# A change to a kernel

A Trainium2 kernel in Tile. Each change is traced through the code before it is run; then its result is given, and at the end why.

## The reference

~~~python
import math
import jax, jax.numpy as jnp
from jax import lax
import numpy as np
D_MODEL = 1024
BATCH = 1
SEQ = 2048
DEPTH = 1
MIX_WIDTH = D_MODEL
GLA_WIDTH = MIX_WIDTH // 2
GLA_HEADS = 4
GLA_DV = GLA_WIDTH // GLA_HEADS
GLA_DK = GLA_DV // 2
GLA_KEY_WIDTH = GLA_HEADS * GLA_DK
GATE_RANK = 16
GATE_TAU = 16.0
CHUNK = 64
FNET_WIDTH = MIX_WIDTH - GLA_WIDTH
FNET_GROUPS = 4
FNET_GDIM = FNET_WIDTH // FNET_GROUPS
LN_EPS = 1e-5
RMS_EPS = 1e-6
DEEPNORM_ALPHA = (2.0 * DEPTH) ** 0.25
DEEPNORM_BETA = (8.0 * DEPTH) ** -0.25
_SPLITS = [GLA_KEY_WIDTH,
           GLA_KEY_WIDTH,
           GLA_WIDTH,
           GATE_RANK,
           GATE_RANK,
           GLA_WIDTH,
           FNET_WIDTH,
           FNET_WIDTH]
IN_WIDTH = sum(_SPLITS)
_OFFSETS = list(np.cumsum(_SPLITS)[:-1])
kernel_name = "hybrid_gla_fnet_deepnorm_encoder"
def _gla_chunked(q, k, v, log_a):
    B, S, H, DK = q.shape
    DV = v.shape[-1]
    n = S // CHUNK
    def to_chunks(t):
        return t.reshape(B, n, CHUNK, H, t.shape[-1]).transpose(1, 0, 3, 2, 4)
    qc, kc, vc, gc = (to_chunks(t) for t in (q, k, v, log_a))
    bc = jnp.cumsum(gc, axis=3)
    mask = jnp.tril(jnp.ones((CHUNK, CHUNK), dtype=bool))[:, :, None]
    def step(state, inp):
        qi, ki, vi, bi = inp
        b_last = bi[:, :, -1:, :]
        diff = bi[:, :, :, None, :] - bi[:, :, None, :, :]
        decay = jnp.exp(jnp.where(mask, diff, -jnp.inf))
        scores = jnp.einsum('bhid,bhjd,bhijd->bhij', qi, ki, decay)
        o = (jnp.einsum('bhij,bhjv->bhiv', scores, vi)
             + jnp.einsum('bhid,bhdv->bhiv', qi * jnp.exp(bi), state))
        k_dec = ki * jnp.exp(b_last - bi)
        state = (jnp.exp(b_last)[:, :, 0, :, None] * state
                 + jnp.einsum('bhjd,bhjv->bhdv', k_dec, vi))
        return state, o
    state0 = jnp.zeros((B, H, DK, DV), jnp.float32)
    _, o = lax.scan(step, state0, (qc, kc, vc, bc))
    return o.transpose(1, 0, 3, 2, 4).reshape(B, S, H, DV)
def _layernorm(x, g, b):
    xf = x.astype(jnp.float32)
    mu = jnp.mean(xf, axis=-1, keepdims=True)
    var = jnp.mean(jnp.square(xf - mu), axis=-1, keepdims=True)
    y = (xf - mu) * lax.rsqrt(var + LN_EPS) * g.astype(jnp.float32) + b.astype(jnp.float32)
    return y.astype(x.dtype)
def setup_inputs(seed: int = 0) -> dict:
    key = jax.random.key(seed)
    ks = jax.random.split(key, 12)
    x = jax.random.normal(ks[0], (BATCH, SEQ, D_MODEL), jnp.float32)
    w_in = jax.random.normal(ks[1], (DEPTH, D_MODEL, IN_WIDTH), jnp.float32) * D_MODEL ** -0.5
    v0, v1 = 2 * GLA_KEY_WIDTH, 2 * GLA_KEY_WIDTH + GLA_WIDTH
    w_in = w_in.at[:, :, v0:v1].multiply(DEEPNORM_BETA)
    w_gate_up_fwd = jax.random.normal(ks[2], (DEPTH, GATE_RANK, GLA_KEY_WIDTH), jnp.float32) * GATE_RANK ** -0.5
    b_gate_fwd = jax.random.normal(ks[3], (DEPTH, GLA_KEY_WIDTH), jnp.float32) * 0.1
    w_gate_up_bwd = jax.random.normal(ks[4], (DEPTH, GATE_RANK, GLA_KEY_WIDTH), jnp.float32) * GATE_RANK ** -0.5
    b_gate_bwd = jax.random.normal(ks[5], (DEPTH, GLA_KEY_WIDTH), jnp.float32) * 0.1
    gla_norm_g = 1.0 + 0.02 * jax.random.normal(ks[6], (DEPTH, GLA_WIDTH), jnp.float32)
    w_fnet = jax.random.normal(ks[7], (DEPTH, FNET_GROUPS, FNET_GDIM, FNET_GDIM), jnp.float32) * FNET_GDIM ** -0.5
    w_out = jax.random.normal(ks[8], (DEPTH, MIX_WIDTH, D_MODEL), jnp.float32) * (MIX_WIDTH ** -0.5 * DEEPNORM_BETA)
    ln_g = 1.0 + 0.02 * jax.random.normal(ks[9], (DEPTH, D_MODEL), jnp.float32)
    ln_b = 0.02 * jax.random.normal(ks[10], (DEPTH, D_MODEL), jnp.float32)
    return {"x": x, "w_in": w_in, "w_gate_up_fwd": w_gate_up_fwd, "b_gate_fwd": b_gate_fwd,
            "w_gate_up_bwd": w_gate_up_bwd, "b_gate_bwd": b_gate_bwd, "gla_norm_g": gla_norm_g,
            "w_fnet": w_fnet, "w_out": w_out, "ln_g": ln_g, "ln_b": ln_b}
def reference(x, w_in, w_gate_up_fwd, b_gate_fwd, w_gate_up_bwd, b_gate_bwd, gla_norm_g,
              w_fnet, w_out, ln_g, ln_b):
    B, S, _ = x.shape
    f32 = jnp.float32
    for l in range(DEPTH):
        proj = jnp.einsum('bsd,de->bse', x, w_in[l])
        q, k, v, gf_lr, gb_lr, z_gla, u, z_fnet = jnp.split(proj, _OFFSETS, axis=-1)
        qh = (q.astype(f32) * (GLA_DK ** -0.5)).reshape(B, S, GLA_HEADS, GLA_DK)
        kh = k.astype(f32).reshape(B, S, GLA_HEADS, GLA_DK)
        vh = v.astype(f32).reshape(B, S, GLA_HEADS, GLA_DV)
        log_af = jax.nn.log_sigmoid(
            jnp.einsum('bsr,rk->bsk', gf_lr.astype(f32), w_gate_up_fwd[l].astype(f32))
            + b_gate_fwd[l].astype(f32)) / GATE_TAU
        log_ab = jax.nn.log_sigmoid(
            jnp.einsum('bsr,rk->bsk', gb_lr.astype(f32), w_gate_up_bwd[l].astype(f32))
            + b_gate_bwd[l].astype(f32)) / GATE_TAU
        log_af = log_af.reshape(B, S, GLA_HEADS, GLA_DK)
        log_ab = log_ab.reshape(B, S, GLA_HEADS, GLA_DK)
        o_fwd = _gla_chunked(qh, kh, vh, log_af)
        flip = lambda t: jnp.flip(t, axis=1)
        o_bwd = flip(_gla_chunked(flip(qh), flip(kh), flip(vh), flip(log_ab)))
        o = o_fwd + o_bwd
        o = o * lax.rsqrt(jnp.mean(jnp.square(o), axis=-1, keepdims=True) + RMS_EPS)
        o = o.reshape(B, S, GLA_WIDTH) * gla_norm_g[l].astype(f32)
        y_gla = o * jax.nn.silu(z_gla.astype(f32))
        ug = u.astype(f32).reshape(B, S, FNET_GROUPS, FNET_GDIM)
        uf = jnp.fft.fft2(ug, axes=(1, 3), norm='ortho').real.astype(f32)
        uf = jnp.einsum('bsgc,gcd->bsgd', uf, w_fnet[l].astype(f32)).reshape(B, S, FNET_WIDTH)
        y_fnet = uf * jax.nn.silu(z_fnet.astype(f32))
        mix = jnp.concatenate([y_gla, y_fnet], axis=-1).astype(x.dtype)
        y = jnp.einsum('bse,ed->bsd', mix, w_out[l])
        x = _layernorm(DEEPNORM_ALPHA * x + y, ln_g[l], ln_b[l])
    return x
_drawn_inputs = setup_inputs
def setup_inputs(seed=0):
    import zlib
    import numpy as np
    out = dict(_drawn_inputs(seed))
    spreads = {}
    factors = {'w_gate_up_fwd': 4.062,
     'b_gate_fwd': 8.0,
     'w_gate_up_bwd': 3.977,
     'b_gate_bwd': 8.0,
     'gla_norm_g': 8.0,
     'ln_g': 2.85,
     'ln_b': 2.921}
    for name, (base, spread) in spreads.items():
        noise = np.random.default_rng([zlib.crc32(name.encode()), seed]).standard_normal(out[name].shape)
        drawn = base * np.exp(spread * noise) if base else spread * noise
        out[name] = __import__('jax').numpy.asarray(drawn.astype(out[name].dtype))
    for name, factor in factors.items():
        out[name] = (out[name] * factor).astype(out[name].dtype)
    return out
~~~

## The kernel

This version passes the check below. Parts that the changes do not touch are left out, as marked.

~~~python
import math
from contextlib import ExitStack
import numpy as np
import concourse.bass as bass
import concourse.tile as tile
from concourse import mybir
F32 = mybir.dt.float32
F32R = mybir.dt.float32r
BF16 = mybir.dt.bfloat16
U8 = mybir.dt.uint8
I32 = mybir.dt.int32
AF = mybir.ActivationFunctionType
ALU = mybir.AluOpType
PSUM = bass.MemoryType.PSUM
DRAM = bass.MemoryType.DRAM
P = 128
SEQ = 2048
DM = 1024
KB = DM // P
BLK = 256
NBLK = SEQ // BLK
NCH = SEQ // P
H = 4
TAU = 16.0
ALPHA = 2.0 ** 0.25
LN_EPS = 1e-5
RMS_EPS64 = 64e-6
MID = 63
LIMIT = 28.0
CAP = math.exp(LIMIT + 1.0)
def f32(ap):
    return ap.bitcast(F32)
class Kern:
    def __init__(self, tc, ctx, a):
        self.tc, self.nc, self.ctx, self.a = tc, tc.nc, ctx, a
    def pool(self, name, bufs=1, space=None, ctx=None):
        kw = {} if space is None else {"space": space}
        return (ctx or self.ctx).enter_context(self.tc.tile_pool(name=name, bufs=bufs, **kw))
    def split(self, hi, lo, src, lo_eng=None, hi_eng=None):
        nc = self.nc
        if hi_eng is None:
            nc.scalar.copy(out=hi, in_=src)
        else:
            hi_eng.tensor_copy(out=hi, in_=src)
        (lo_eng or nc.vector).tensor_tensor(out=lo, in0=src, in1=f32(hi), op=ALU.subtract)
    def load_w(self, tag, src, nkb, cols, eng=None):
        nc = self.nc
        w = self.wpool.tile([P, 2, nkb, cols], F32R, name=tag + "_w", tag=tag)
        for k in range(nkb):
            for c in range(0, cols, 512):
                cs = slice(c, c + 512)
                raw = self.xpool.tile([P, 512], F32, name="wraw", tag="wraw", bufs=4)
                nc.sync.dma_start(out=raw, in_=src[:, k, cs])
                self.split(w[:, 0, k, cs], w[:, 1, k, cs], raw, eng, eng)
        return w
    def load_first(self):
        nc, a = self.nc, self.a
        w = self.wpool.tile([P, 2, KB, 512], F32R, name="wA_w", tag="wA")
        halves = []
        for hf in range(2):
            xr = self.xpool.tile([P, 4, BLK], F32, name="xraw", tag="xraw", bufs=2)
            t = self.xpool.tile([P, 2, 4, BLK], F32R, name="xhl", tag="xhl", bufs=4)
            halves.append(t)
            for k in range(4):
                kb = 4 * hf + k
                nc.sync.dma_start(out=xr[:, k], in_=a["xt"][0, :, kb, :])
                wr = self.xpool.tile([P, 512], F32, name="wraw", tag="wraw", bufs=4)
                nc.sync.dma_start(out=wr, in_=a["w_u"][:, kb, :])
                self.split(t[:, 0, k], t[:, 1, k], xr[:, k])
                self.split(w[:, 0, kb], w[:, 1, kb], wr)
        return halves, w
    def load_x(self, b, lo_eng=None):
        nc = self.nc
        halves = []
        for hf in range(2):
            raw = self.xpool.tile([P, 4, BLK], F32, name="xraw", tag="xraw", bufs=2)
            nc.sync.dma_start(out=raw, in_=self.a["xt"][b, :, 4 * hf:4 * hf + 4, :])
            t = self.xpool.tile([P, 2, 4, BLK], F32R, name="xhl", tag="xhl", bufs=4)
            self.split(t[:, 0], t[:, 1], raw, lo_eng)
            halves.append(t)
        return halves
    def proj_t(self, ps, xh, w, c0):
        for k in range(KB):
            x = xh[k // 4]
            for i, (s, m) in enumerate(((0, 0), (0, 1), (1, 0))):
                self.nc.tensor.matmul(ps, w[:, s, k, c0:c0 + P], x[:, m, k % 4, :],
                                      start=(k == 0 and i == 0), stop=(k == KB - 1 and i == 2))
    def proj_n(self, ps, xh, w, t, c0, cols, ks=range(KB)):
        for k in ks:
            x = xh[k // 4]
            for i, (s, m) in enumerate(((0, 0), (0, 1), (1, 0))):
                self.nc.tensor.matmul(ps, x[:, s, k % 4, t * P:(t + 1) * P], w[:, m, k, c0:c0 + cols],
                                      start=(k == 0 and i == 0), stop=(k == KB - 1 and i == 2))
    def ps(self, tag, shape, bufs):
        return self.psum.tile(shape, F32, name=tag, tag=tag, bufs=bufs)
    def mm(self, shape):
        return self.ps("mm", shape, 4)
    def pa(self, shape):
        return self.ps("pa", shape, 2)
    def pg(self, shape):
        return self.ps("pg", shape, 2)
    def run(self):
        nc, a = self.nc, self.a
        self.const = self.pool("const")
        self.dram = self.pool("scr", space=DRAM)
        self.psum = self.pool("psum", space=PSUM)
        d = self.dram
        self.u_d = [d.tile([P, 512], F32, name=f"u_d{n}") for n in range(NCH)]
        self.zf_d = [d.tile([P, 4, BLK], F32, name=f"zf_d{b}") for b in range(NBLK)]
        self.zg_d = [d.tile([P, 4, BLK], F32, name=f"zg_d{b}") for b in range(NBLK)]
        self.mf_d = d.tile([P, 4, SEQ], F32, name="mf_d")
        self.q_d = [d.tile([P, 4, BLK], F32, name=f"q_d{b}") for b in range(NBLK)]
        self.oi_d = [d.tile([P, 2, 512], F32, name=f"oi_d{b}") for b in range(NBLK)]
        with ExitStack() as ctx:
            self.open_main(ctx)
            with ExitStack() as fctx:
                self.fpool = self.pool("pf", ctx=fctx)
                self.phase1()
                self.phase2()
            self.phase3()
            self.phase4()
        self.general()
    def open_main(self, ctx):
        self.mctx = ctx
        self.wpool = self.pool("wts", ctx=ctx)
        self.xpool = self.pool("xs", ctx=ctx)
    def phase1(self):
        nc, a = self.nc, self.a
        with ExitStack() as ctx:
            st = self.pool("p1", ctx=ctx)
            x0, wu = self.load_first()
            self.gn = self.const.tile([P, 4], F32, name="gn")
            nc.sync.dma_start(out=self.gn, in_=a["gn"])
            wz = self.load_w("wB", a["w_zf"], KB, 512)
            for b in range(NBLK):
                xh = x0 if b == 0 else self.load_x(b)
                pu = [self.mm([P, 512]) for _ in range(2)]
                if b == 0:
                    for k in range(KB):
                        for t in range(2):
                            self.proj_n(pu[t], xh, wu, t, 0, 512, (k,))
                for t in range(2):
                    ps = pu[t]
                    if b > 0:
                        self.proj_n(ps, xh, wu, t, 0, 512)
                    us = st.tile([P, 512], F32, name="us", tag="us", bufs=3)
                    nc.vector.tensor_copy(out=us, in_=ps)
                    nc.sync.dma_start(out=self.u_d[2 * b + t], in_=us)
                zs = st.tile([P, 4, BLK], F32, name="zs", tag="zs", bufs=2)
                for c in range(4):
                    ps = self.mm([P, BLK])
                    self.proj_t(ps, xh, wz, c * P)
                    nc.scalar.activation(out=zs[:, c], in_=ps, func=AF.Silu)
                nc.sync.dma_start(out=self.zf_d[b], in_=zs)
                if b == 3:
                    self.wzg = self.load_w("wC", a["w_zg"], KB, 512)
                if b == 5:
                    ident = self.ident = self.const.tile([P, P], F32, name="ident")
                    nc.sync.dma_start(out=ident, in_=a["ident"])
                    mf = self.mf = self.const.tile([P, P], F32, name="mf")
                    nc.sync.dma_start(out=mf, in_=a["maskf"])
                    mb = self.mb = self.const.tile([P, 512], U8, name="mb")
                    nc.vector.tensor_scalar(out=mb.rearrange("p (h i) -> p h i", h=4),
                                            in0=mf.rearrange("p (o i) -> p o i", o=1).broadcast_to([P, 4, P]),
                                            scalar1=0.0, scalar2=None, op0=ALU.is_equal)
                    wgr = self.xpool.tile([97, 512], F32, name="wgr", tag="wraw", bufs=4)
                    wg = self.wg = self.const.tile([98, 512], F32R, name="wg")
                    wgl = self.xpool.tile([97, 512], F32R, name="wgl", tag="wraw", bufs=4)
                    nc.sync.dma_start(out=wgr, in_=a["wg"])
                    nc.scalar.copy(out=wg[0:97], in_=wgr)
                    nc.vector.tensor_tensor(out=wgl, in0=wgr, in1=f32(wg[0:97]), op=ALU.subtract)
                    nc.vector.tensor_copy(out=wg[64:96], in_=f32(wgl[64:96]))
                    wlo_d = self.dram.tile([1, 512], F32, name="wlo_d")
                    nc.sync.dma_start(out=wlo_d, in_=f32(wgl[96:97]))
                    nc.sync.dma_start(out=f32(wg[97:98]), in_=wlo_d)
                if b == 4:
                    cs = self.xpool.tile([P, 2, P], F32, name="cs", tag="wraw", bufs=4)
                    nc.sync.dma_start(out=cs, in_=a["cs"])
                    wf = self.xpool.tile([P, 512], F32, name="wf", tag="wraw", bufs=4)
                    nc.sync.dma_start(out=wf, in_=a["wf"])
                    wcs = self.wcs = self.fpool.tile([P, 2, 2, 512], F32R, name="wcs")
                    for i in range(2):
                        ps = self.pa([P, 512])
                        nc.tensor.matmul(ps, cs[:, i], wf, start=True, stop=True)
                        self.split(wcs[:, i, 0], wcs[:, i, 1], ps)
    def phase2(self):
        nc, a = self.nc, self.a
        with ExitStack() as ctx:
            fp = self.pool("p2", ctx=ctx)
            et = self.wpool.tile([P, 2, 9, 384], F32R, name="et", tag="wB")
            for k in range(9):
                raw = self.xpool.tile([P, 384], F32, name="eraw", tag="wraw", bufs=4)
                nc.sync.dma_start(out=raw, in_=a["etab"][:, k])
                self.split(et[:, 0, k], et[:, 1, k], raw)
            wcs = self.wcs
            def zg_block(b):
                xh = self.load_x(b, nc.gpsimd)
                for c in range(4):
                    zs = fp.tile([P, BLK], F32, name="zs2", tag="zs2", bufs=4)
                    ps = self.mm([P, BLK])
                    self.proj_t(ps, xh, self.wzg, c * P)
                    self.last_silu = nc.scalar.activation(out=zs, in_=ps, func=AF.Silu)
                    nc.scalar.activation(out=zs, in_=zs, func=AF.Copy, scale=self.gn[:, c:c + 1])
                    nc.sync.dma_start(out=self.zg_d[b][:, c], in_=zs)
                    yield
            fw = self.wpool.tile([P, 56, P], F32, name="fw", tag="wA")
            def fft(g, out):
                V = nc.vector
# ... lines 209 to 220 left out
                def stt(out, x, s, y, op=ALU.add):
                    V.scalar_tensor_tensor(out=out, in0=x, scalar=float(s), in1=y, op0=ALU.mult, op1=op)
                def tt(out, x, y, op):
                    V.tensor_tensor(out=out, in0=x, in1=y, op=op)
                ADD, SUB = ALU.add, ALU.subtract
                e, o = eo[:, 0:8], eo[:, 8:16]
                F, D = tm[:, 0:4], tm[:, 4:8]
                tt(F, e[:, 0:4], e[:, 4:8], ADD)
                tt(D, e[:, 0:4], e[:, 4:8], SUB)
                BR = lambda k: bb[:, k]
                BI = lambda k: bb[:, 8 + k]
# ... lines 232 to 243 left out
                A = tm[:, 0:3]
                B = tm[:, 3:6]
# ... lines 246 to 267 left out
                for i, (lo, st) in enumerate(((1, 1), (3, 1), (5, 1), (0, 7))):
                    t = fp.tile([P, 2, 4, P], F32R, name="bhl", tag="bhl", bufs=4)
# ... lines 270 to 277 left out
            def stage2(g, bt, ks):
                yhl = fp.tile([P, 2, 2, 256], F32R, name="yhl", tag="yhl", bufs=2)
# ... lines 280 to 296 left out
            def mixdown(g, ks, yhl, yv):
# ... lines 298 to 314 left out
                qs = fp.tile([P, 2, P], F32, name="qs", tag="qs")
# ... lines 316 to 320 left out
            def gate_f(g, yf):
                for b in range(NBLK):
                    zf = fp.tile([P, BLK], F32, name="zfl", tag="zfl", bufs=3)
                    nc.sync.dma_start(out=zf, in_=self.zf_d[b][:, g, :])
                    yb = yf[:, b * BLK:(b + 1) * BLK]
                    nc.gpsimd.tensor_tensor(out=yb, in0=yb, in1=zf, op=ALU.mult)
                    if b % 2:
                        bs = slice((b - 1) * BLK, (b + 1) * BLK)
                        nc.sync.dma_start(out=self.mf_d[:, g, bs], in_=yf[:, bs])
            def fnet_pe():
# ... lines 331 to 336 left out
                for g in range(4):
                    nb = []
                    nf = fft(g + 1, nb) if g < 3 else iter(())
                    yf = fp.tile([P, SEQ], F32, name="yf", tag="yf", bufs=2)
# ... lines 341 to 357 left out
            def zg_all():
                for b in range(NBLK):
                    yield from zg_block(b)
            ga, gb = zg_all(), fnet_pe()
            def wvg_load():
                w = self.wvg = self.wpool.tile([P, 2, KB, 544], F32R, name="wA_w", tag="wA")
                raws = []
                for k in range(KB + 4):
                    if k < KB:
                        raw = self.xpool.tile([P, 512], F32, name="wraw", tag="wraw", bufs=4)
                        nc.sync.dma_start(out=raw, in_=a["w_vg"][:, k, 0:512])
                        raws.append((raw, w[:, 0, k, 0:512], w[:, 1, k, 0:512]))
                    elif k == KB:
                        raw = self.xpool.tile([P, KB, 32], F32, name="wraw", tag="wraw", bufs=4)
# ... lines 372 to 392 left out
    def phase3(self):
        nc, a = self.nc, self.a
        V = nc.vector
        S = self.wpool.tile([P, NCH, 512], F32, name="S", tag="wC")
        self.S = S
        nc.gpsimd.memset(S[0:64, 0, :], 0.0)
        nc.gpsimd.memset(S[64:128, NCH - 1, :], 0.0)
        cmid = self.const.tile([P, NCH, 4], F32, name="cmid")
        cend = self.const.tile([P, NCH, 4], F32, name="cend")
        cst = self.const.tile([P, NCH, 4], F32, name="cst")
        alpha = self.const.tile([P, NCH, 4], F32, name="alpha")
# ... lines 404 to 410 left out
        with ExitStack() as ctx:
            gp = self.pool("p3", ctx=ctx)
            rst = gp.tile([P, 2, 512], BF16, name="rst")
# ... lines 414 to 417 left out
            one = gp.tile([P, 1], F32, name="one")
            nc.vector.memset(one, 1.0)
            def gate_evac(pg_, t, rn):
                sl = pg_[:, 240:272]
                nc.scalar.copy(out=rn[:, t, 0:32].bitcast(F32R), in_=sl)
                V.tensor_copy(out=rn[:, t, 64:96], in_=rn[:, t, 0:32])
                V.tensor_tensor(out=rn[:, t, 32:64].bitcast(F32R), in0=sl, in1=rn[:, t, 0:32], op=ALU.subtract)
            state = {}
            def pw_part(xh, t, blk):
                pw = self.mm([P, 272])
                self.proj_n(pw, xh, wvg, t, 272, 272)
                v = gp.tile([P, 512], F32, name="v", tag="v", bufs=4)
                blk["v"].append(v)
                gate_evac(pw, t, blk["rn"])
                nc.scalar.copy(out=v[:, 272:512], in_=pw[:, 0:240])
            def pv_part(xh, t, blk):
                pv = self.mm([P, 272])
                self.proj_n(pv, xh, wvg, t, 0, 272)
                nc.scalar.copy(out=blk["v"][t][:, 0:272], in_=pv)
            def gates(b, blk):
                rn = blk["rn"]
                tp = self.pg([P, 2, P])
                R = gp.tile([98, BLK], F32R, name="R", tag="R", bufs=1)
# ... lines 441 to 444 left out
                g = gp.tile([P, 4, BLK], F32, name="g", tag="g", bufs=2)
                zs = []
                for i in range(2):
                    z = self.pg([P, 2, BLK])
                    for h in range(2):
                        hh = 2 * i + h
                        nc.tensor.matmul(z[:, h], wg[:, hh * P:(hh + 1) * P], R, start=True, stop=True)
                    gi = g[:, 2 * i:2 * i + 2]
                    nc.scalar.activation(out=gi, in_=z, func=AF.Abs)
                    with self.tc.issue_after(self.preload.ins):
                        nc.scalar.activation(out=gi, in_=gi, func=AF.Exp, scale=-1.0)
                    nc.scalar.activation(out=gi, in_=gi, func=AF.Ln, bias=one, scale=1.0)
                    V.scalar_tensor_tensor(out=gi, in0=z, scalar=0.0, in1=gi, op0=ALU.min, op1=ALU.subtract)
                c = gp.tile([P, 4, BLK], F32, name="c", tag="c", bufs=2)
                g2 = g.rearrange("p h t -> p (h t)")
                c2 = c.rearrange("p h t -> p (h t)")
                r2 = rst.rearrange("p t s -> p (t s)")
                V.tensor_tensor_scan(out=c2[0:64], data0=r2[0:64], data1=g2[0:64], initial=0.0,
                                     op0=ALU.mult, op1=ALU.add)
                V.tensor_tensor_scan(out=c2[64:128, ::-1], data0=r2[64:128, ::-1], data1=g2[64:128, ::-1], initial=0.0,
                                     op0=ALU.mult, op1=ALU.add)
                c8 = c.rearrange("p h (t j) -> p (h t) j", j=P)
                g8 = g.rearrange("p h (t j) -> p (h t) j", j=P)
                V.tensor_tensor(out=g8, in0=c8, in1=c8[:, :, MID:MID + 1].broadcast_to([P, 8, P]), op=ALU.subtract)
                cv = c.rearrange("p h (t j) -> p t h j", j=P)
                gv = g.rearrange("p h (t j) -> p t h j", j=P)
                cs_ = slice(2 * b, 2 * b + 2)
                V.tensor_copy(out=cmid[:, cs_], in_=cv[:, :, :, MID])
                V.tensor_copy(out=cend[0:64, cs_], in_=gv[0:64, :, :, P - 1])
                V.tensor_copy(out=cend[64:128, cs_], in_=gv[64:128, :, :, 0])
                V.tensor_copy(out=cst[0:64, cs_], in_=gv[0:64, :, :, 0])
                V.tensor_copy(out=cst[64:128, cs_], in_=gv[64:128, :, :, P - 1])
                eq = c
                nc.scalar.activation(out=eq, in_=g, func=AF.Exp, scale=1.0 / TAU)
                nc.scalar.activation(out=g, in_=g, func=AF.Exp, scale=-1.0 / TAU)
                blk["eq"], blk["ek"] = eq, g
            def scaled(o, e, ps):
                for par in range(2):
                    for dr in range(2):
                        ds = slice(64 * dr, 64 * dr + 64)
                        V.scalar_tensor_tensor(out=o[ds, par::2], in0=e[ds, par::2], scalar=CAP,
                                               in1=ps[64 * par:64 * par + 64], op0=ALU.min, op1=ALU.mult)
                return o
            def qk(xh, c0):
                ps = self.mm([P, 2, BLK])
                for i in range(2):
                    self.proj_t(ps[:, i], xh, wqk, c0 + i * P)
                return ps
            def gla_a(b, t, blk):
                q, k = blk["q"], blk["k"]
                ts_ = slice(t * P, (t + 1) * P)
                af = self.pa([P, 4, P])
                ab = self.pa([P, 4, P])
                for h in range(4):
                    nc.tensor.matmul(af[:, h], k[0:64, h, ts_], q[0:64, h, ts_], start=True, stop=True)
                for h in range(4):
                    nc.tensor.matmul(ab[:, h], k[64:128, h, ts_], q[64:128, h, ts_], start=True, stop=True)
                kt = self.pg([P, 4, P])
                for h in range(4):
                    nc.tensor.transpose(kt[:, h], k[:, h, ts_], ident)
                at = gp.tile([P, 4, P], F32, name="at", tag="at", bufs=2)
                V.tensor_tensor(out=at, in0=af, in1=mf.rearrange("p (o i) -> p o i", o=1).broadcast_to([P, 4, P]), op=ALU.mult)
                V.copy_predicated(at.rearrange("p h i -> p (h i)"), mb, ab.rearrange("p h i -> p (h i)"))
                ks = gp.tile([P, 4, P], F32, name="ks", tag="ks", bufs=2)
                nc.scalar.copy(out=ks, in_=kt)
                blk["at"], blk["ks"] = at, ks
            def gla_b(b, t, blk):
                n = 2 * b + t
                at, ks, v = blk["at"], blk["ks"], blk["v"][t]
                up = self.pg([P, 512])
                for h in range(4):
                    nc.tensor.matmul(up[:, h * P:(h + 1) * P], ks[:, h], v[:, h * P:(h + 1) * P], start=True, stop=True)
                if n + 1 < NCH:
                    nc.scalar.copy(out=S[0:64, n + 1], in_=up[0:64])
                if n > 0:
                    nc.scalar.copy(out=S[64:128, n - 1], in_=up[64:128])
                op = self.pg([P, 512])
                for h in range(4):
                    nc.tensor.matmul(op[:, h * P:(h + 1) * P], v[:, h * P:(h + 1) * P], at[:, h], start=True, stop=True)
                nc.scalar.copy(out=blk["oi"][:, t], in_=op)
                if t == 1 and b < NBLK - 1:
                    nc.sync.dma_start(out=self.oi_d[b], in_=blk["oi"])
            def alphas(b):
                n0, n1 = 2 * b, 2 * b + 1
                lo = max(n0 - 1, 0)
                tf = gp.tile([P, 2, 4], F32, name="tf", tag="tf", bufs=2)
                m = n1 - lo
                V.tensor_tensor(out=tf[0:64, 0:m], in0=cend[0:64, lo:n1], in1=cmid[0:64, lo + 1:n1 + 1], op=ALU.add)
                V.tensor_tensor(out=tf[64:128, 0:m], in0=cend[64:128, lo + 1:n1 + 1], in1=cmid[64:128, lo:n1], op=ALU.add)
                nc.scalar.activation(out=alpha[0:64, lo:n1], in_=tf[0:64, 0:m], func=AF.Exp, scale=1.0 / TAU)
                nc.scalar.activation(out=alpha[64:128, lo + 1:n1 + 1], in_=tf[64:128, 0:m], func=AF.Exp, scale=1.0 / TAU)
            prev = None
            for b in range(NBLK):
                xh = self.load_x(b)
                rn = gp.tile([P, 2, 96], F32, name="rn", tag="rn", bufs=2)
                blk = {"v": [], "rn": rn}
                pw_part(xh, 0, blk)
                if prev:
                    gla_a(b - 1, 0, prev)
                pw_part(xh, 1, blk)
                if b == 0:
                    pv_part(xh, 0, blk)
                    pv_part(xh, 1, blk)
                gates(b, blk)
                alphas(b)
                if prev:
                    gla_b(b - 1, 0, prev)
                    gla_a(b - 1, 1, prev)
                qps = qk(xh, 0)
                blk["q"] = scaled(self.px.tile([P, 4, BLK], F32, name="qp", tag="qp", bufs=2), blk["eq"], qps)
                if prev:
                    gla_b(b - 1, 1, prev)
                    self.chain_f(2 * b - 2, 2 * b)
                if b > 0:
                    pv_part(xh, 0, blk)
                if b == NBLK - 1:
                    pv_part(xh, 1, blk)
                kps = qk(xh, 256)
                blk["k"] = scaled(gp.tile([P, 4, BLK], F32, name="kp", tag="kp"), blk["ek"], kps)
                blk["oi"] = self.px.tile([P, 2, 512], F32, name="oi", tag="oi", bufs=2)
                if b < NBLK - 1:
                    nc.sync.dma_start(out=self.q_d[b], in_=blk["q"])
                if 0 < b < NBLK - 1:
                    pv_part(xh, 1, blk)
                prev = blk
            b = NBLK
            self.p4_start(prev)
            for t in range(2):
                gla_a(b - 1, t, prev)
                gla_b(b - 1, t, prev)
                self.outp(self.head[NCH - 1 - t], [4, 5, 6, 7])
            self.chain_f(2 * b - 2, 2 * b)
            self.find_range(gp)
    def find_range(self, gp):
        V, nc = self.nc.vector, self.nc
        fl = gp.tile([P, NCH * 4], F32, name="fl")
        V.scalar_tensor_tensor(out=fl, in0=self.cend.rearrange("p n h -> p (n h)"), scalar=-1.0,
                               in1=self.cst.rearrange("p n h -> p (n h)"), op0=ALU.mult, op1=ALU.max)
        fm = gp.tile([P, 2], F32, name="fm")
        V.tensor_reduce(out=fm[:, 0:1], in_=fl, axis=mybir.AxisListType.X, op=ALU.max)
        V.tensor_scalar(out=fm[:, 1:2], in0=fm[:, 0:1], scalar1=LIMIT * TAU, scalar2=None, op0=ALU.is_gt)
        fs = self.pg([1, 1])
        one = gp.tile([P, 1], F32, name="fone")
        V.memset(one, 1.0)
        nc.tensor.matmul(fs, fm[:, 1:2], one, start=True, stop=True)
        self.flag = self.const.tile([1, 1], I32, name="flag")
        V.tensor_copy(out=self.flag, in_=fs)
    def p4_start(self, last=None):
        a = self.a
        self.blks = {}
        if last:
            self.blks[NBLK - 1] = {"qp": last["q"], "oi": last["oi"]}
        self.wof = self.load_w("wA", a["w_out"][:, 4:8], 4, 1024)
        self.p4_load(NBLK - 1)
        self.head = {n: self.p4_head(n) for n in (NCH - 1, NCH - 2)}
        self.wog = self.load_w("wB", a["w_out"][:, 0:4], 4, 1024)
    def p4_load(self, b):
        nc = self.nc
        d = self.blks.setdefault(b, {})
        mf = d["mf"] = self.xpool.tile([P, 4, BLK], F32, name="mf4", tag="xraw", bufs=2)
        nc.sync.dma_start(out=mf, in_=self.mf_d[:, :, b * BLK:(b + 1) * BLK])
        if "qp" not in d:
            d["qp"] = self.px.tile([P, 4, BLK], F32, name="qp4", tag="qp", bufs=2)
            nc.sync.dma_start(out=d["qp"], in_=self.q_d[b])
            d["oi"] = self.px.tile([P, 2, 512], F32, name="oi4", tag="oi", bufs=2)
            nc.sync.dma_start(out=d["oi"], in_=self.oi_d[b])
    def general(self):
        reg = self.nc.values_load(self.flag[0:1, 0:1], min_val=0, max_val=P)
        with self.tc.If(reg > 0):
            with ExitStack() as ctx:
                gp = self.pool("gen", ctx=ctx)
                for h in range(H):
                    self.general_head(gp, h)
            with ExitStack() as ctx:
                self.open_main(ctx)
                self.px = self.pool("px0", ctx=ctx)
                self.S = self.wpool.tile([P, NCH, 512], F32, name="S0", tag="wC")
                self.nc.vector.memset(self.S, 0.0)
                self.p4_start()
                self.phase4()
    def general_head(self, gp, h):
        nc, a = self.nc, self.a
        V = nc.vector
        wq = gp.tile([P, KB, 2, 64], F32, name="gwq", tag="gwq")
        wk = gp.tile([P, KB, 2, 64], F32, name="gwk", tag="gwk")
        wv = gp.tile([P, KB, P], F32, name="gwv", tag="gwv")
        wl = gp.tile([P, KB, 32], F32, name="gwl", tag="gwl")
        wz = gp.tile([33, P], F32, name="gwz", tag="gwz")
        for i in range(2):
            nc.sync.dma_start(out=wq[:, :, i], in_=a["w_qk"][:, :, h * 64:h * 64 + 64])
            nc.sync.dma_start(out=wk[:, :, i], in_=a["w_qk"][:, :, 256 + h * 64:256 + h * 64 + 64])
        nc.sync.dma_start(out=wv, in_=a["w_vg"][:, :, h * P:(h + 1) * P])
        nc.sync.dma_start(out=wl, in_=a["w_vg"][:, :, 512:544])
        nc.sync.dma_start(out=wz[0:32], in_=a["wg"][0:32, h * P:(h + 1) * P])
        nc.sync.dma_start(out=wz[32:33], in_=a["wg"][96:97, h * P:(h + 1) * P])
        one = gp.tile([P, 1], F32, name="gone", tag="gone")
        V.memset(one, 1.0)
        q, k, v, al = [gp.tile([P, SEQ], F32, name=f"g{c}", tag=f"g{c}") for c in "qkva"]
        lr = gp.tile([33, BLK], F32, name="glr", tag="glr")
        V.memset(lr[32:33], 1.0)
        for b in range(NBLK):
            bs = slice(b * BLK, (b + 1) * BLK)
            x = gp.tile([P, KB, BLK], F32, name="gx", tag="gx", bufs=2)
            nc.sync.dma_start(out=x, in_=a["xt"][b])
            for w, o in ((wq.rearrange("p k i d -> p k (i d)"), q), (wk.rearrange("p k i d -> p k (i d)"), k), (wv, v)):
                ps = self.mm([P, BLK])
                for kb in range(KB):
                    nc.tensor.matmul(ps, w[:, kb], x[:, kb], start=(kb == 0), stop=(kb == KB - 1))
                V.tensor_copy(out=o[:, bs], in_=ps)
            ps = self.mm([P, BLK])
            for kb in range(KB):
                nc.tensor.matmul(ps[0:32], wl[:, kb], x[:, kb], start=(kb == 0), stop=(kb == KB - 1))
            V.tensor_copy(out=lr[0:32], in_=ps[0:32])
            z = self.pg([P, BLK])
            nc.tensor.matmul(z, wz, lr, start=True, stop=True)
            g = gp.tile([P, BLK], F32, name="gg", tag="gg")
            nc.scalar.activation(out=g, in_=z, func=AF.Abs)
            nc.scalar.activation(out=g, in_=g, func=AF.Exp, scale=-1.0)
            nc.scalar.activation(out=g, in_=g, func=AF.Ln, bias=one, scale=1.0)
            V.scalar_tensor_tensor(out=g, in0=z, scalar=0.0, in1=g, op0=ALU.min, op1=ALU.subtract)
            nc.scalar.activation(out=al[:, bs], in_=g, func=AF.Exp, scale=1.0 / TAU)
        vd = self.dram.tile([P, SEQ], F32, name=f"vd{h}")
        od = self.dram.tile([P, SEQ], F32, name=f"od{h}")
        nc.sync.dma_start(out=vd, in_=v)
        with self.tc.For_i(0, P, 1) as i:
            s = gp.tile([P, SEQ], F32, name="gs", tag="gs")
            st = gp.tile([P, SEQ], F32, name="gst", tag="gst")
            row = gp.tile([1, SEQ], F32, name="grow", tag="grow")
            nc.sync.dma_start(out=s, in_=vd[bass.ds(i, 1), :].broadcast_to([P, SEQ]))
            V.tensor_tensor(out=s, in0=s, in1=k, op=ALU.mult)
            V.tensor_tensor_scan(out=st[0:64], data0=al[0:64], data1=s[0:64], initial=0.0, op0=ALU.mult, op1=ALU.add)
            V.tensor_tensor_scan(out=st[64:128, ::-1], data0=al[64:128, ::-1], data1=s[64:128, ::-1], initial=0.0,
                                 op0=ALU.mult, op1=ALU.add)
            V.tensor_tensor(out=st, in0=st, in1=q, op=ALU.mult)
            for c in range(4):
                cs = slice(c * 512, (c + 1) * 512)
                ps = self.mm([1, 512])
                nc.tensor.matmul(ps, one, st[:, cs], start=True, stop=True)
                V.tensor_copy(out=row[:, cs], in_=ps)
            nc.sync.dma_start(out=od[bass.ds(i, 1), :], in_=row)
        o = gp.tile([P, SEQ], F32, name="go", tag="gs")
        nc.sync.dma_start(out=o, in_=od)
        for n in range(NCH):
            nc.sync.dma_start(out=self.oi_d[n // 2][:, n % 2, h * P:(h + 1) * P], in_=o[:, n * P:(n + 1) * P])
    def chain_step(self, dst, src, n, dr):
        ds = slice(64 * dr, 64 * dr + 64)
        S = self.S
        E = self.nc.gpsimd
        E.tensor_tensor(out=S[ds, dst], in0=S[ds, dst], in1=S[ds, src], op=ALU.add)
        d3 = S[ds, dst].rearrange("p (h v) -> p h v", h=4)
        al = self.alpha[ds, n].rearrange("p (h o) -> p h o", o=1).broadcast_to([64, 4, P])
        E.tensor_tensor(out=d3, in0=d3, in1=al, op=ALU.mult)
    def chain_f(self, n0, n1):
        for n in range(max(n0 - 1, 0), min(n1 - 1, NCH - 1)):
            if n + 1 < NCH:
                self.chain_step(n + 1, n, n, 0)
    def p4_head(self, n):
        t = n % 2
        mix = self.xpool.tile([P, 2, 8, P], F32R, name="mix", tag="xhl", bufs=4)
        self.split(mix[:, 0, 4:8], mix[:, 1, 4:8], self.blks[n // 2]["mf"][:, :, t * P:(t + 1) * P])
        return {"mix": mix}
    def outp(self, c, ebs, halves=(0, 1)):
        nc = self.nc
        w = self.wof if ebs[0] >= 4 else self.wog
        if ebs[0] >= 4:
            c["y"] = [self.mm([P, 512]) for _ in range(2)]
        for hf in halves:
            y = c["y"][hf]
            for eb in ebs:
                for i, (s, m) in enumerate(((0, 0), (0, 1), (1, 0))):
                    nc.tensor.matmul(y, c["mix"][:, s, eb], w[:, m, eb % 4, hf * 512:hf * 512 + 512],
                                     start=(eb == 4 and i == 0), stop=(eb == 3 and i == 2))
    def phase4(self):
        nc, a = self.nc, self.a
        V = nc.vector
        with ExitStack() as ctx:
            p4 = self.pool("p4", ctx=ctx)
            lng = p4.tile([P, DM], F32, name="lng")
            lnb = p4.tile([P, DM], F32, name="lnb")
            nc.sync.dma_start(out=lng, in_=a["ln_g"].broadcast_to([P, DM]))
            nc.sync.dma_start(out=lnb, in_=a["ln_b"].broadcast_to([P, DM]))
            ones = p4.tile([P, P], F32R, name="ones")
            nc.vector.memset(f32(ones), 1.0 / P)
            e1 = p4.tile([P, 2], F32, name="e1")
            nc.vector.memset(e1[:, 0:1], RMS_EPS64)
            nc.vector.memset(e1[:, 1:2], LN_EPS)
            zgm = {}
            def prep(n):
                b, t = n // 2, n % 2
                ts_ = slice(t * P, (t + 1) * P)
                if t == 1 and b not in self.blks:
                    self.p4_load(b)
                d = self.blks[b]
                if "zg" not in d:
                    d["zg"] = p4.tile([P, 4, BLK], F32, name="zg4", tag="zg4", bufs=1)
                    nc.sync.dma_start(out=d["zg"], in_=self.zg_d[b])
                qp, oi, zg = d["qp"][:, :, ts_], d["oi"][:, t], d["zg"][:, :, ts_]
                c = self.head.pop(n, None) or self.p4_head(n)
                xr = p4.tile([P, DM], F32, name="xr", tag="xr", bufs=2)
                nc.sync.dma_start(out=xr, in_=a["x"][n * P:(n + 1) * P, :])
                if n < NCH - 1:
                    with ExitStack() as ia:
                        if n + 3 in zgm:
                            ia.enter_context(self.tc.issue_after(zgm[n + 3].ins))
                        self.chain_step(n, n + 1, n + 1, 1)
                ip = self.pa([P, 512])
                for h in range(4):
                    hs = slice(h * P, (h + 1) * P)
                    nc.tensor.matmul(ip[:, hs], self.S[:, n, hs], qp[:, h], start=True, stop=True)
                o = p4.tile([P, 512], F32, name="o4", tag="o4", bufs=2)
                V.tensor_tensor(out=o, in0=ip, in1=oi, op=ALU.add)
                sq = p4.tile([P, 512], F32, name="sq", tag="sq", bufs=2)
                nc.scalar.activation(out=sq, in_=o, func=AF.Square)
                shl = p4.tile([P, 2, 512], F32R, name="shl", tag="shl", bufs=1)
                self.split(shl[:, 0], shl[:, 1], sq)
                c.update(o=o, zg=zg, xr=xr, sq=sq, shl=shl, n=n)
                return c
            def norm(c):
                ms = self.pg([P, 512])
                nc.tensor.matmul(ms, ones, c["shl"][:, 0], start=True, stop=False)
                nc.tensor.matmul(ms, ones, c["shl"][:, 1], start=False, stop=True)
                rs, o, zg, mix = c["sq"], c["o"], c["zg"], c["mix"]
                nc.scalar.activation(out=rs, in_=ms, func=AF.Ln, bias=e1[:, 0:1], scale=1.0)
                nc.scalar.activation(out=rs, in_=rs, func=AF.Exp, scale=-0.5)
                V.tensor_tensor(out=o, in0=o, in1=rs, op=ALU.mult)
                o3 = o.rearrange("p (h j) -> p h j", h=4)
                zgm[c["n"]] = nc.gpsimd.tensor_tensor(out=zg, in0=o3, in1=zg, op=ALU.mult)
                self.split(mix[:, 0, 0:4], mix[:, 1, 0:4], zg)
            def finish(n, c):
                xr = c["xr"]
                r = p4.tile([P, DM], F32, name="r", tag="r", bufs=2)
                st = p4.tile([P, 2, 6], F32, name="st", tag="st", bufs=2)
                for hf, y in enumerate(c["y"]):
                    hs = slice(hf * 512, hf * 512 + 512)
                    V.scalar_tensor_tensor(out=r[:, hs], in0=xr[:, hs], scalar=ALPHA, in1=y, op0=ALU.mult, op1=ALU.add)
                    V.bn_stats(out=st[:, hf], in_=r[:, hs])
                mv = p4.tile([P, 4], F32, name="mv", tag="mv", bufs=2)
                V.bn_aggr(out=mv[:, 0:2], in_=st)
                nc.scalar.activation(out=mv[:, 2:3], in_=mv[:, 1:2], func=AF.Ln, bias=e1[:, 1:2], scale=1.0)
                nc.scalar.activation(out=mv[:, 2:3], in_=mv[:, 2:3], func=AF.Exp, scale=-0.5)
                V.scalar_tensor_tensor(out=mv[:, 3:4], in0=mv[:, 0:1], scalar=-1.0, in1=mv[:, 2:3], op0=ALU.mult, op1=ALU.mult)
                if n == 0:
                    for hf in range(2):
                        hs = slice(hf * 512, hf * 512 + 512)
                        V.scalar_tensor_tensor(out=r[:, hs], in0=r[:, hs], scalar=mv[:, 0:1], in1=lng[:, hs],
                                               op0=ALU.subtract, op1=ALU.mult)
                        V.scalar_tensor_tensor(out=r[:, hs], in0=r[:, hs], scalar=mv[:, 2:3], in1=lnb[:, hs],
                                               op0=ALU.mult, op1=ALU.add)
                        nc.sync.dma_start(out=a["out"][n * P:(n + 1) * P, hs], in_=r[:, hs])
                    return
                nc.scalar.activation(out=r, in_=r, func=AF.Identity, bias=mv[:, 3:4], scale=mv[:, 2:3])
                V.tensor_tensor(out=r, in0=r, in1=lng, op=ALU.mult)
                nc.gpsimd.tensor_tensor(out=r, in0=r, in1=lnb, op=ALU.add)
                nc.sync.dma_start(out=a["out"][n * P:(n + 1) * P, :], in_=r)
# ... lines 799 to 813 left out
def _layout(inp):
# ... lines 815 to 817 left out
    d["x"] = np.ascontiguousarray(x)
    d["xt"] = np.ascontiguousarray(x.reshape(NBLK, BLK, KB, P).transpose(0, 3, 2, 1))
    w = f("w_in")[0].reshape(KB, P, 2592).transpose(1, 0, 2)
    cut = lambda lo, hi: np.ascontiguousarray(w[:, :, lo:hi])
# ... lines 822 to 844 left out
def kernel(**inputs):
# ... lines 846 to 849 left out
    for name, arr in _layout(inputs).items():
        key = f"in_{name}_dram"
        arrays[key] = arr
        aps[name] = nc.dram_tensor(key, arr.shape, mybir.dt.from_np(arr.dtype), kind="ExternalInput").ap()
    aps["out"] = nc.dram_tensor("out_0_dram", (SEQ, DM), F32, kind="ExternalOutput").ap()
# ... lines 855 to 860 left out
~~~

## The check

Each version is built for the chip and then run in the instruction-level simulator with its race detector on. The run must end, and the outputs must be finite and agree with the reference within bounds. A version can fail by a data race, a semaphore race, a deadlock, NaN or inf, wrong values, a read of memory that it has not written, or a refusal by the build. The simulator fills memory that was never written with NaN and refuses most reads of bytes that still belong to an earlier tile. Tile gives a tile its slot at its first write; tiles of one tag take their slots in the order in which the code first writes them, while other ready work may be reordered; a deadlock over slots is found when the kernel is built.

## Change 1, to the kernel above

~~~diff
--- before.py
+++ after.py
@@ -26,7 +26,7 @@
 LN_EPS = 1e-5
 RMS_EPS64 = 64e-6
 MID = 63
-LIMIT = 28.0
+LIMIT = 0.5
 CAP = math.exp(LIMIT + 1.0)
 def f32(ap):
     return ap.bitcast(F32)
@@ -620,6 +620,8 @@
                 self.px = self.pool("px0", ctx=ctx)
                 self.S = self.wpool.tile([P, NCH, 512], F32, name="S0", tag="wC")
                 self.nc.vector.memset(self.S, 0.0)
+                for b in range(NBLK):
+                    self.nc.sync.dma_start(out=self.q_d[b], in_=self.S[:, 0:2].rearrange("p n (h t) -> p (n h) t", h=2))
                 self.p4_start()
                 self.phase4()
     def general_head(self, gp, h):
~~~

### Trace

1. Diff. Hunk 1: `LIMIT` goes from 28.0 to 0.5. It feeds `CAP` (exp(29) becomes exp(1.5), about 4.48) and the threshold `LIMIT * TAU` (448 becomes 8). Hunk 2: inside `If(reg > 0)`, eight sync DMAs write `q_d[0..7]` from `S[:, 0:2]` after the memset and before `p4_start()`.

2. Does the flag now fire? `cst` on partitions 0:64 is `g[..,0]` after subtracting `c[MID]`, the negated sum of 63 log-sigmoids. The up weights have std about 0.25·4 = 1 over rank 16, so pre-activations have std near 4 and mean log-sigmoid is about -1.8. A 63-step sum is over 100, far above 8 and mostly below 448. `fm[:, 1:2]` is therefore 1.0 on essentially all partitions, `fs` is at most 128, and `values_load(... max_val=P)` admits it. The branch is taken, so the final output comes from `general()`.

3. Can the first pass go non-finite? `eq` and `ek` are the same exponentials as before, and `scaled` takes `ALU.min` with 4.48, only lowering them. `oi`, `S` and the first output are wrong but finite. The epsilons under both Ln calls are unchanged. These results matter only if the second pass reuses them.

4. What does the second pass reuse? `mf_d` and `zg_d` come from phases 1 and 2, untouched by `CAP`. `oi_d` is rewritten: `for n in range(NCH)` with `h` 0..3 covers `oi_d[n // 2][:, n % 2, h*P:(h+1)*P]`, every byte of all eight, including `oi_d[7]`, which phase 3 skips.

5. Who writes `q_d[7]`? Phase 3 stores only `if b < NBLK - 1`, so blocks 0..6. `p4_start()` with `last=None` clears `blks`, and `p4_load(7)` reads `self.q_d[7]`. Hunk 2 writes it first. Shape: `S[:, 0:2]` is [128,2,512]; split with h=2 gives t=256, and strides 512 and 256 merge to [128,4,256], equal to `q_d[b]`. `memset(self.S, 0.0)` defines the source; partitions stay in dim 0.

6. Order of the new DMAs. Vector memset to DMA is a tracked RAW on tile `S0`; DMA to `p4_load` is a tracked RAW on DRAM tile `q_d[b]`; first-pass reads of `q_d` precede as WAR. Later `chain_step` writes on GpSimd to `S` rows 0 and 1 are WAR against these reads. The Trainium skill's DMA page requires the completion semaphore between dependent DMAs; these are tile dependencies, for which Tile emits waits.

7. Is the inter-chunk term zero? `chain_step(n, n+1, n+1, 1)` adds zero and multiplies by `alpha[64:128, n+1]`, indices 1..15. `alphas` writes `lo + 1:n1 + 1`: b=0 gives 1, b=1 gives 2..3, b=7 gives 14..15. Exponents are sums of non-positive logs, so alpha is finite. `S` stays 0, `qp` is 0, `ip` is 0, and `o = oi`.

8. Is `general_head` right? q and k use columns h·64 and 256+h·64, duplicated on both halves; `scaled` likewise maps head 2i+par to `ps[64*par:...]`, i. v uses h·128 and gates 512:544, matching `pg_[:, 240:272]` at offset 272. `lr` row 32 is 1 against bias row 96 of `wg`. `al` is exp(logsigmoid/16).

9. Scan trips: i=0, i=64 and i=127 broadcast `vd` row i, multiply by k, scan forward on 0:64 and reversed on 64:128. Both include the diagonal, as the reference's two directions do. The ones-matmul sums 128 partitions over four 512-column pieces, all of `row`. `od` gets all 128 rows before `o` reads it. `o` is [v, token], the same layout as `op` from `matmul(op[...], v, at)`. The missing 64^-0.5 is covered by `RMS_EPS64`.

10. Slots: `s` and `o` share tag `gs`; `o` is written after the loop's back-edge barrier. PSUM uses mm 4, pa 2, pg 2, eight banks. No allocation is added; `S0` was already in `wC`.

11. Second `phase4()`: `head` is fresh, with no "y" from an earlier `outp(..., [4..7])`. The driver loop in phase4 is partly left out, as is `_layout`. A missing "y" would raise a KeyError at trace time, and this branch was already traced in the passing version. Output rows are stored twice; the second store is in the `If`, in program order after the first.

12. Weighing. No certain fault appears. Residual risks are first-time execution of the branch: run length of 512 loop trips, and ordering of the repeated stores to `out`. The riskiest new access is the read of `q_d[7]`, closed by `dma_start(out=self.q_d[b], ...)` over all `NBLK`. The forecast is a pass through the general path.

Verdict before the run: it passes the check (chance of passing: 80 in 100).

### Result

The version passed the check.

## Why change 1 passed

A near version produced NaN or inf:

~~~text
NonfiniteError: q_d7_103 has 131072 nan elements, 100%
~~~

From that version to this one:

~~~diff
--- before.py
+++ after.py
@@ -621,4 +621,6 @@
                 self.S = self.wpool.tile([P, NCH, 512], F32, name="S0", tag="wC")
                 self.nc.vector.memset(self.S, 0.0)
+                for b in range(NBLK):
+                    self.nc.sync.dma_start(out=self.q_d[b], in_=self.S[:, 0:2].rearrange("p n (h t) -> p (n h) t", h=2))
                 self.p4_start()
                 self.phase4()
~~~

Lowering `LIMIT` to 0.5 makes the threshold `LIMIT * TAU` equal 8, so the drawn gates very likely raise the flag and `general()` runs.

There `self.p4_start()` is called with `last=None`. `self.blks` starts empty, and `p4_load(NBLK - 1)` fetches `qp4` from `self.q_d[7]`. Phase 3 stores `q_d[b]` only `if b < NBLK - 1`, so `q_d[7]` has no writer there.

The near version reported `q_d7_103 has 131072 nan elements, 100%`. 128·4·256 is 131072, so the whole tile was unwritten. Its run also shows that the branch is entered. Zeros in `S` did not help: the message names `q_d7_103`, which `p4_load` reads before any matmul of `S` with `qp`.

The added `for b in range(NBLK)` DMAs fill all eight tiles from two memset rows of `S0`, and the fill comes before `p4_start()`. With `S` and `qp` both zero, `ip` is zero and `o` equals the `oi` that `general_head` rewrote for all 16 chunks.

The passing kernel has the same gap. With `LIMIT` at 28.0 the threshold is 448, and the branch was likely not taken (no printed run shows the flag). That the unwritten `q_d[7]` reads as NaN comes from the check and the message; the missing writer comes from the code.

On a chip. No chip run of this version is shown, and a pass in the simulator leaves that open.

The trace in hindsight. The forecast was right. Step 5 decided it: it found that `q_d[7]` has no phase 3 store and that the new DMAs write it first. The near run confirms this.

Recounted: 0.5·16 is 8; alpha indices run 1, 2..3, up to 14..15; 272 + 240 is 512; PSUM takes 4 + 2 + 2 banks; four heads of 128 trips give 512.

Step 2 rested on an estimate of the gate sums; the near message settles that the branch runs. Steps 8 and 11 leaned on `_layout` and the phase4 driver, both left out. The pass settles the doubts of step 12 over run length and repeated stores to `out`, in the simulator only.

To carry over. When a threshold change makes a fallback branch run, list every DRAM tile that the branch reloads and check that each index has a writer, above all the last block, which the main path may keep in SBUF and never store.
